# A change to a kernel

A Trainium2 kernel in Tile. Each change is traced through the code before it is run; then its result is given, and at the end why.

## The inputs

From the reference program:

~~~python
D_MODEL = 1024
BATCH = 1
SEQ = 1024
DEPTH = 1
MLA_HEADS = 8
QK_NOPE = 64
QK_ROPE = 32
V_DIM = 64
Q_LORA = 384
KV_LORA = 256
ROPE_BASE = 10000.0
Q_BLOCK = 128
MLA_OUT = MLA_HEADS * V_DIM
RWKV_HEADS = 8
RWKV_HEAD = 64
RWKV_DIM = RWKV_HEADS * RWKV_HEAD
DECAY_LORA = 64
AAA_LORA = 64
GATE_LORA = 128
LNX_EPS = 64e-5
N_DIR = 2
N_BRANCH = 2
MLA_IN = Q_LORA + KV_LORA + QK_ROPE
RWKV_IN = 3 * RWKV_DIM + N_DIR * DECAY_LORA + N_DIR * AAA_LORA + GATE_LORA
GATE_IN = N_BRANCH * D_MODEL
IN_DIM = MLA_IN + RWKV_IN + GATE_IN
N_GROUPS = 4
EXPERTS_PER_GROUP = 8
N_EXPERTS = N_GROUPS * EXPERTS_PER_GROUP
TOP_K = 2
D_EXPERT = 256
MOE_BLOCK = 128
NORM_EPS = 1e-6
DEPTH_2 = 2
N_MIXERS = 2
HEAD_DIM = 64
N_Q_HEADS = D_MODEL // HEAD_DIM
N_KV_HEADS = N_Q_HEADS // 4
GQA_GROUP = N_Q_HEADS // N_KV_HEADS
WINDOW = 128
BLOCK = 128
ROT_DIM = HEAD_DIM // 4
ROPE_THETA = 500000.0
LRU_WIDTH = D_MODEL
LRU_BLOCKS = 4
LRU_BLOCK_W = LRU_WIDTH // LRU_BLOCKS
CONV_WIDTH = 4
def setup_inputs(seed=0):
    out = dict(first_inputs(seed))
    for name, value in second_inputs(seed + 1).items():
        if name != "x":
            out[name + "_2"] = value
    return out
def setup_inputs(seed=0):
    import zlib
    import numpy as np
    out = dict(_drawn_inputs(seed))
    spreads = {}
    factors = {'q_norm_g': 8.0,
     'kv_norm_g': 8.0,
     'k_k': 62.824,
     'lnx_g': 29.592,
     'lnx_b': 29.685,
     'gate_b': 8.0,
     'router_group_b': 23.763,
     'router_expert_b': 27.484,
     'attn_sink_2': 64.0,
     'lru_b_rgate_2': 56.771,
     'lru_b_igate_2': 33.373,
     'w_up': 3.797,
     'a0': 4.512,
     'k_a': 6.872,
     'r_k': 3.189,
     'norm_ffn_g': 6.366}
    for name, (base, spread) in spreads.items():
        noise = np.random.default_rng([zlib.crc32(name.encode()), seed]).standard_normal(out[name].shape)
        drawn = base * np.exp(spread * noise) if base else spread * noise
        out[name] = __import__('jax').numpy.asarray(drawn.astype(out[name].dtype))
    for name, factor in factors.items():
        out[name] = (out[name] * factor).astype(out[name].dtype)
    return out
~~~

## The kernel

This version passes the check below. Parts that the changes do not touch are left out, as marked.

~~~python
from contextlib import ExitStack
import numpy as np
import concourse.bass as bass
import concourse.tile as tile
from concourse import mybir
F32 = mybir.dt.float32
F32R = mybir.dt.float32r
BF16 = mybir.dt.bfloat16
I32 = mybir.dt.int32
AF = mybir.ActivationFunctionType
OP = mybir.AluOpType
AX = mybir.AxisListType
T = 1024
D = 1024
KD = D // 128
NPAIR = 4
CH = 64
# ... lines 18 to 72 left out
def _vectors(i):
    cols, o = [], 0
    def add(name, a):
# ... lines 76 to 79 left out
        cols.append(a)
# ... lines 81 to 92 left out
def arrays(i):
# ... lines 94 to 101 left out
    order = list(range(1536, 1920))
    for p in range(4):
        for s in range(3):
            order += [512 * s + 128 * p + c for c in range(128)]
    idx = [RW0 + c for c in order] + list(range(640))
# ... lines 107 to 121 left out
    for h in range(8):
        n, r, w = wq[:, h, :64], wq[:, h, 64:], wq[:, h, sw]
        hq.append(np.concatenate([r, w, n] if h % 2 else [n, r, w], 1))
# ... lines 125 to 164 left out
    a["w13"] = _chunks(np.concatenate([i["w1"][0], i["w3"][0]], 2))
    a["w2"] = np.ascontiguousarray(i["w2"][0].reshape(32, 2, 128, 1024).transpose(0, 2, 1, 3)).reshape(32, 128, 2048)
    return a
class Prog:
    def __init__(self, tc, A):
        self.tc, self.nc, self.A = tc, tc.nc, A
    def consts(self, pool, temp):
        nc = self.nc
        tiles = []
        for p, n in ((temp, "cstb"), (pool, "cst")):
            t = p.tile([128, self.A[n].shape[1]], F32, name=n)
            nc.sync.dma_start(t, self.A[n])
            tiles.append(t)
# ... lines 178 to 214 left out
    def v(self, name, j=None):
        o, n = VOFF[name]
        if j is None:
            return self.vec[:, o:o + n]
        return self.vec[:, o + j:o + j + 1]
    def split(self, hi, lo, src):
        return self.nc.scalar.activation(hi, src, AF.Copy), self.nc.vector.tensor_sub(lo, src, hi.bitcast(F32))
# ... lines 222 to 233 left out
    def mm3(self, ps, lh, ll, rh, rl, first, last):
        t = self.nc.tensor
        t.matmul(ps, lh, rh, start=first, stop=False)
        t.matmul(ps, lh, rl, start=False, stop=False)
        t.matmul(ps, ll, rh, start=False, stop=last)
    def order(self, later, first):
        self.tc.add_manual_dep(later.ins, first.ins.name, mybir.DependencyInfo(
            mybir.DependencyClass.NoSync, mybir.DependencyReason.DATA), reason="one accumulation at a time")
# ... lines 242 to 264 left out
def s1(P, hpool, wpool, psum, dbg=None):
    nc, A = P.nc, P.A
# ... lines 267 to 281 left out
def z_tile(P, spool, psum, hT, m, use):
    nc = P.nc
    hh, hl = hT
    raw = spool.tile([128, KD, 128], F32, name="w_raw", bufs=1)
    nc.sync.dma_start(raw, P.A["w_in"][m].rearrange("p (k c) -> p k c", c=128))
    wh = spool.tile([128, KD, 128], F32R, name="w_hi")
    wl = spool.tile([128, KD, 128], F32R, name="w_lo")
    P.split(wh, wl, raw)
# ... lines 290 to 295 left out
def phase_a(P, zpool, spool, psum, hT, after=lambda j: None):
# ... lines 297 to 310 left out
    for m in range(37):
# ... lines 312 to 323 left out
        elif m < 20:
# ... lines 325 to 337 left out
            src = pt[:, 0:16].rearrange("p (b o) -> p b o", o=2)[:, :, 0]
            if j in (0, 3):
                nc.vector.tensor_copy(P.sms[:, w], src)
            else:
                nc.vector.tensor_add(P.sms[:, w], P.sms[:, w], src)
# ... lines 343 to 367 left out
class Rwkv:
    def __init__(self, P, pool, big, tmp, pc):
        self.P, self.pool, self.big, self.tmp, self.pc = P, pool, big, tmp, pc
# ... lines 371 to 379 left out
    def own(self, dram, pool, psw):
# ... lines 381 to 387 left out
        for b in range(4):
            t = pool.tile([128, NH, 128], F32, name=f"bd{b}", bufs=1)
            self.P.nc.gpsimd.memset(t, 0.0)
            self.bd.append(t)
    def ps(self, u=None):
        if not isinstance(u, int):
            return (self.pc if u is None else u).tile([128, 2, 512], F32, name="pc")[:, 0]
# ... lines 395 to 400 left out
    def load(self, name, src, g):
        t = self.t(name)
        self.P.nc.sync.dma_start(t, src[:, HT * g:HT * g + HT])
        return t
# ... lines 405 to 407 left out
    def stats(self, src, scale, u=None):
        P, nc, ps = self.P, self.P.nc, self.ps(u)
        for b in range(4):
            nc.tensor.matmul(ps[:, 2 * b:2 * b + 2], src[:, 128 * b:128 * b + 128], P.c("h2"), start=True, stop=True)
# ... lines 412 to 415 left out
        P, nc, ps = self.P, self.P.nc, self.ps(u)
# ... lines 417 to 422 left out
    def keys(self, p, g):
        P, nc, tmp = self.P, self.P.nc, self.tmp
        k = self.load("k", P.zr[3 * p + 1], g)
# ... lines 426 to 435 left out
        P, nc, ps = self.P, self.P.nc, self.ps(0)
# ... lines 437 to 455 left out
    def gram(self, lb, AR, da, mask, dr):
        P, nc = self.P, self.P.nc
        for g in range(2):
# ... lines 459 to 464 left out
            if mask is None:
# ... lines 466 to 469 left out
    def prep(self, p, d, g):
        P, nc, pool, tmp = self.P, self.P.nc, self.pp, self.pp
# ... lines 472 to 492 left out
        W = self.t("t0")
        nc.scalar.activation(W, cum, AF.Exp, scale=-CDEC)
# ... lines 495 to 497 left out
        k = self.load("k", P.zr[3 * p + 1], tg)
        kn = self.load("nkk", P.kn[p], tg)
# ... lines 500 to 505 left out
        r = self.load("r", P.zr[3 * p], tg)
# ... lines 507 to 521 left out
        v = self.load("v", P.zr[3 * p + 2], tg)
# ... lines 523 to 537 left out
    def inverse(self, p):
        P, nc, pool = self.P, self.P.nc, self.pp
# ... lines 540 to 546 left out
        at = lambda u, h, b: slice(32 * u + 16 * h + 8 * b, 32 * u + 16 * h + 8 * b + 8)
        for u in units:
            for h, b in part:
                nc.sync.dma_start(Ld[at(u, h, b)], L[u, rows(h, b), :, 32 * b:32 * b + 32].rearrange("j c t -> c j t"))
# ... lines 551 to 562 left out
        for u in units:
# ... lines 564 to 569 left out
            for x, t in ((0, Xn), (1, XT)):
                for h, b in part:
                    nc.sync.dma_start(t[rows(h, b), :, 32 * b:32 * b + 32], E[at(u, h, b), x].rearrange("c i j -> i c j"))
# ... lines 573 to 584 left out
    def finish(self, p, g, u=None):
        P, nc, tmp = self.P, self.P.nc, self.tmp
        y, y1 = self.load("y0", P.yd[p], g), self.load("y1", P.yd[4 + p], 1 - g)
# ... lines 588 to 600 left out
        ks, k1 = self.load("kds", P.kd[2 * p], g), self.load("kd1", P.kd[2 * p + 1], 1 - g)
        nc.vector.tensor_add(ks, ks, k1[:, ::-1])
        bo = self.load("r", P.zr[3 * p], g)
        v = self.load("v", P.zr[3 * p + 2], g)
        sg = self.load("sgd", P.sgd, g)
# ... lines 606 to 616 left out
def rwkv_chain(P, pool, psum, p):
# ... lines 618 to 621 left out
    def mm(ps, terms):
        last = [None, None]
        n = len(terms(0))
        for x in range(n):
            for u in U2:
                l, r = terms(u)[x]
                for h in range(2):
                    i = nc.tensor.matmul(ps[h2[h], h, 64 * u:64 * u + 64], l[h2[h]], r[h2[h]],
                                         start=(x == 0 and u == 0), stop=(x == n - 1), skip_group_check=True)
                    if last[h] is not None:
                        P.order(i, last[h])
# ... lines 633 to 636 left out
    for c in range(NCH):
# ... lines 638 to 642 left out
        A, Rr = (R[:, :, 128 * o + CH * m:128 * o + CH * m + CH] for m in range(2))
# ... lines 644 to 646 left out
        if S is not None:
# ... lines 648 to 652 left out
        mm(ps, lambda u: ([(A[:, u], S[:, u])] if S is not None else []) + [(LA[:, u], VT[:, u])])
# ... lines 654 to 658 left out
        if c < NCH - 1:
# ... lines 660 to 662 left out
            for h in range(2):
                src = ps[h2[h], h, 0:128].rearrange("p (u t) -> p u t", t=CH)
                if S is None:
                    nc.vector.tensor_copy(Sn[h2[h]], src)
                else:
                    nc.vector.tensor_add(Sn[h2[h]], src, SW[h2[h]])
        ps = pst()
        mm(ps, lambda u: ([(S[:, u], Rr[:, u])] if S is not None else []) + [(VT[:, u], MK[:, u]), (Ut[:, u], MB[:, u])])
# ... lines 671 to 676 left out
def mla(P, dram, pool, psum):
    nc, A = P.nc, P.A
    P.om = [dram.tile([128, T], F32, name=f"om{j}") for j in range(4)]
# ... lines 680 to 707 left out
    def keys(pr):
# ... lines 709 to 722 left out
        for g in range(2):
            ps = psum.tile([128, 4, 128], F32, name="pj", tag="pj")
            for b in range(4):
                bs = slice(128 * (4 * g + b), 128 * (4 * g + b) + 128)
                for k in range(2):
                    i = nc.tensor.matmul(ps[:, b], zk[:, k, bs], wv[:, k], start=(k == 0), stop=(k == 1))
                    if k == 0 and b:
                        P.order(i, last)
# ... lines 731 to 747 left out
    for h in range(8):
# ... lines 749 to 761 left out
            bs = slice(128 * (b % 4), 128 * (b % 4) + 128)
            S = psum.tile([128, 512], F32, name="S", bufs=MS)
            P.mm3(S, qh[:, bs], ql[:, bs], kh[:, s], kl[:, s], True, True)
            nc.vector.reduce_max(m[:, b, q:q + 1], S, axis=AX.X)
            nm = pool.tile([128, 1], F32, name="nm", bufs=4)
            nc.vector.tensor_scalar(nm, m[:, b, q:q + 1], -sc, None, op0=OP.mult)
            p = pool.tile([128, 512], F32, name="p", bufs=3)
            nc.scalar.activation(p, S, AF.Exp, bias=nm, scale=sc, accum_out=rs[:, b, q:q + 1])
            return p
        def flip(p, q):
            pp = psum.tile([128, 4, 128], F32, name="pt", bufs=MT)
            for k in range(4):
                nc.tensor.transpose(pp[:, k], p[:, 128 * k:128 * k + 128], P.c("ident"))
            pt = pool.tile([128, 4, 128], F32, name="pts", bufs=2)
            if q:
                nc.scalar.activation(pt, pp, AF.Copy)
            else:
                nc.vector.tensor_copy(pt, pp)
            return pt
        po = None
        def values(b, q, pt):
            nonlocal po, last
            if q == 0:
                po = psum.tile([128, 2, 64], F32, name="po", tag="pj")
            for k in range(4):
                i = nc.tensor.matmul(po[:, q], pt[:, k], V[:, 4 * q + k, 64 * par:64 * par + 64],
                                     start=(k == 0), stop=(k == 3))
                if q and k == 0:
                    P.order(i, last)
                last = i
            if q:
                nc.vector.tensor_copy(O2[:, b], po)
        last = None
        qq = [None]
        todo = [(b, q) for b in range(8) for q in range(2)]
        ps_, pts = {}, {}
        for n in range(len(todo) + 2):
            if n < len(todo):
                ps_[n] = score(*todo[n])
            if 0 <= n - 1 < len(todo):
                pts[n - 1] = flip(ps_.pop(n - 1), todo[n - 1][1])
            if n >= 2:
                values(*todo[n - 2], pts.pop(n - 2))
            if n == 4:
                nq = queries(h, 1)
            if n == 12 and h < 7:
                if par:
                    Vn = keys(pr + 1)
                nq = queries(h + 1, 0)
        mm = pool.tile([128, 8, 1], F32, name="mm", bufs=2)
        nc.vector.tensor_max(mm[:, :, 0], m[:, :, 0], m[:, :, 1])
        nc.vector.tensor_sub(m, m, mm.to_broadcast([128, 8, 2]))
        nc.scalar.activation(m, m, AF.Exp, scale=sc)
        nc.vector.tensor_mul(rs, rs, m)
        nc.vector.tensor_add(mm[:, :, 0], rs[:, :, 0], rs[:, :, 1])
        nc.vector.reciprocal(mm, mm)
        nc.vector.tensor_mul(m, m, mm.to_broadcast([128, 8, 2]))
        nc.vector.tensor_mul(O2, O2, m[:, :, :, None].to_broadcast([128, 8, 2, 64]))
        nc.vector.tensor_add(O[:, :, 64 * par:64 * par + 64], O2[:, :, 0], O2[:, :, 1])
        if par:
            for g in range(2):
                pp = psum.tile([128, 4, 128], F32, name="pj", tag="pj")
                for k in range(4):
                    nc.tensor.transpose(pp[:, k], O[:, 4 * g + k], P.c("ident"))
                ot = pool.tile([128, 512], F32, name="ot", bufs=1)
                nc.scalar.activation(ot, pp.rearrange("p a t -> p (a t)"), AF.Copy)
# ... lines 828 to 847 stand in the diff
        return tuple(t.rearrange("p (n c) -> p n c", n=n) for t in (hi, lo))
    def hold(self, free, n, act, dve):
        self.late = [()] * free + [(act, dve)] * n
def branch_out(P, W, pools, pb, psum, src, done):
    nc, A = P.nc, P.A
    opool, gpool, pool = pools
    for q in range(2):
        s = slice(512 * q, 512 * q + 512)
        oh = opool.tile([128, 8, 512], F32R, name="oh")
        ol = opool.tile([128, 8, 512], F32R, name="ol")
        for j in range(8):
            o = opool.tile([128, 512], F32, name="oraw", bufs=3)
            nc.sync.dma_start(o, src[j][:, s])
            P.split(oh[:, j], ol[:, j], o)
        mh = pool.tile([128, 8, 512], F32R, name="mh")
        ml = pool.tile([128, 8, 512], F32R, name="ml")
        for m2 in range(4):
            wh, wl = W(A["w_br"][m2], 16)
            for i in range(2):
                m = 2 * m2 + i
                p2 = []
                for br in range(2):
                    ps = pb.tile([128, 512], F32, name=f"br{br}", bufs=1 + br)
                    for k in range(4):
                        kk, x = 4 * br + k, 8 * i + 4 * br + k
                        P.mm3(ps, wh[:, x], wl[:, x], oh[:, kk], ol[:, kk], k == 0, k == 3)
                    p2.append(ps)
                t = []
                for br in range(2):
                    g = gpool.tile([128, 512], F32, name="gate", bufs=6)
                    nc.sync.dma_start(g, P.gt[8 * br + m][:, s])
                    nc.vector.scalar_tensor_tensor(g, g, 1.0, p2[br], op0=OP.add, op1=OP.mult)
                    t.append(g)
                nc.vector.tensor_add(t[0], t[0], t[1])
                nc.scalar.activation(mh[:, m], t[0], AF.Copy, scale=0.5)
                nc.vector.scalar_tensor_tensor(ml[:, m], t[0], 0.5, mh[:, m].bitcast(F32), op0=OP.mult,
                                               op1=OP.subtract)
        xs = []
        for n in range(2):
            w = [W(A["w_out"][2 * n + h], 4) for h in range(2)]
            for b in range(4):
                if n == 0:
                    x = pool.tile([128, D], F32, name="x1", bufs=5)
                    nc.sync.dma_start(x, A["x"][4 * q + b])
                    xs.append(x)
                bs = slice(128 * b, 128 * b + 128)
                ps = psum.tile([128, 512], F32, name="wo", bufs=2)
                for k in range(8):
                    wh, wl = w[k // 4]
                    P.mm3(ps, mh[:, k, bs], ml[:, k, bs], wh[:, k % 4], wl[:, k % 4], k == 0, k == 7)
                x = xs[b][:, 512 * n:512 * n + 512]
                nc.vector.tensor_add(x, x, ps)
                if n == 1:
                    done(4 * q + b, xs[b])
def row_scale(P, pool, x, g, bufs=2):
    nc = P.nc
    ss = pool.tile([128, 1], F32, name="n_ss", bufs=4)
    rs = pool.tile([128, 1], F32, name="n_rs", bufs=4)
    out = pool.tile([128, D], F32, name="n_out", bufs=bufs)
    nc.scalar.activation(out, x, AF.Square, accum_out=ss)
    nc.vector.tensor_scalar(ss, ss, 1.0 / D, 1e-6, op0=OP.mult, op1=OP.add)
    P.rsqrt1(pool, rs, ss)
    nc.vector.scalar_tensor_tensor(out, x, rs, g, op0=OP.mult, op1=OP.mult)
    return out
def transpose_rows(P, psum, x, dst):
    for g in range(2):
# ... lines 914 to 917 left out
class Moe1:
    def __init__(self, P, dram, keep, pool, psum):
        nc, A = P.nc, P.A
        self.P, self.pool, self.psum = P, pool, psum
# ... lines 922 to 936 left out
        P, nc = self.P, self.P.nc
# ... lines 938 to 946 left out
    def first(self, x, m, n, name):
        nc, sm = self.P.nc, self.sm
        oh = sm.tile([128, 8, n], F32, name=name)
        io = self.P.c("iota32")[:, None, 0:n].to_broadcast([128, 8, n])
        bc = lambda a: a[:, :, None].to_broadcast([128, 8, n])
        ix = sm.tile([128, 8], F32, name=name + "_ix")
        nc.vector.tensor_tensor(oh, x, bc(m), op=OP.is_lt)
        nc.vector.scalar_tensor_tensor(oh, oh, 64.0, io, op0=OP.mult, op1=OP.add)
        nc.vector.tensor_reduce(ix, oh, axis=AX.X, op=OP.min)
        nc.vector.tensor_tensor(oh, io, bc(ix), op=OP.is_equal)
        return oh
    def route(self, sm):
        P, nc, self.sm = self.P, self.P.nc, sm
# ... lines 960 to 964 left out
        goh = self.first(lgg, gm, 4, "goh")
# ... lines 966 to 976 left out
        oh0 = self.first(sel, m0, 8, "oh0")
        nc.vector.scalar_tensor_tensor(sel, oh0, -1e30, sel, op0=OP.mult, op1=OP.add)
        nc.vector.reduce_max(m1, sel, axis=AX.X)
        oh1 = self.first(sel, m1, 8, "oh1")
# ... lines 981 to 1011 left out
        nc.vector.tensor_single_scalar(ci, ci, 7, op=OP.arith_shift_right)
        xb, end = sm.tile([128, 32], F32, name="xb"), sm.tile([128, 32], F32, name="xend")
        nc.vector.tensor_scalar(xb, ci, 0.0, None, op0=OP.max)
        nc.vector.tensor_tensor_scan(end, P.c("one32"), xb, 0.0, op0=OP.mult, op1=OP.add)
        le = sm.tile([128, 16, 32], F32, name="le")
        nc.vector.tensor_tensor(le, end[:, None, :].to_broadcast([128, 16, 32]),
                                P.c("iota32")[:, 0:16, None].to_broadcast([128, 16, 32]), op=OP.is_le)
        ov = self.keep.tile([128, 2, 16], F32, name="m_ov")
        nc.vector.reduce_sum(ov[:, 0], le, axis=AX.X)
        nc.vector.tensor_mul(le, le, xb[:, None, :].to_broadcast([128, 16, 32]))
        nc.vector.reduce_sum(ov[:, 1], le, axis=AX.X)
        nc.vector.tensor_sub(ov[:, 1], P.c("iota32")[:, 0:16], ov[:, 1])
        nc.vector.tensor_scalar(ov[:, 1], ov[:, 1], 128.0, 128.0, op0=OP.mult, op1=OP.add)
        nc.vector.tensor_scalar(ov[:, 0], ov[:, 0], 31.0, None, op0=OP.min)
        self.ov = ov
        self.oi = self.keep.tile([1, 8], I32, name="m_oi")
        nc.vector.tensor_copy(self.oi, end[0:1, 31:32].to_broadcast([1, 8]))
    def fetch(self, pm, a1):
        P, nc, pool = self.P, self.P.nc, self.pool
        oh = pool.tile([128, 8, 128], BF16, name="m_oh", bufs=2)
        nc.vector.tensor_tensor(oh, P.iota1[:, None, :].to_broadcast([128, 8, 128]),
                                pm[:, :, None].to_broadcast([128, 8, 128]), op=OP.is_equal)
        ps = self.psum.tile([128, 512], F32, name="mi", bufs=1)
        for b in range(8):
            nc.tensor.matmul(ps[:, 0:6], oh[:, b], a1(b), start=(b == 0), stop=(b == 7))
        e = pool.tile([128, 1], F32, name="m_e", bufs=4)
        nc.vector.tensor_scalar(e, ps[:, 0:1], 0.5, 4096.0, op0=OP.is_lt, op1=OP.mult)
        sums = pool.tile([128, 2], F32, name="m_sums", bufs=4)
        nc.vector.reduce_sum(sums, ps[:, 0:6].rearrange("p (a c) -> p a c", c=3), axis=AX.X)
        ix = pool.tile([128, 1], I32, name="m_ix", bufs=4)
        nc.vector.scalar_tensor_tensor(ix, e, -1.0, sums[:, 0:1], op0=OP.add, op1=OP.add)
        xg = pool.tile([128, D], F32, name="m_xg", bufs=2)
        nc.gpsimd.memset(xg, 0.0)
        nc.gpsimd.indirect_dma_start(out=xg, out_offset=None, in_=self.h2,
                                     in_offset=bass.IndirectOffsetOnAxis(ap=ix[:, :1], axis=0),
                                     bounds_check=T - 1, oob_is_err=False)
        return ix, sums[:, 1:2], split_rows(P, pool, self.psum, xg)
    def expert(self, e):
        return self.fetch(self.pb[:, :, e], lambda b: self.a1[:, b, e])
    def hidden(self, xt, w):
        P, nc, pool = self.P, self.P.nc, self.pool
        xh, xl = xt
        ps = self.psum.tile([128, 512], F32, name="g1", bufs=2)
        for k in range(8):
            wh, wl = w[k // 4]
            P.mm3(ps, xh[:, k], xl[:, k], wh[:, k % 4], wl[:, k % 4], k == 0, k == 7)
        hid = pool.tile([128, 256], F32, name="m_hid", bufs=2)
        nc.scalar.activation(hid, ps[:, 0:256], AF.Silu)
        nc.vector.tensor_mul(hid, hid, ps[:, 256:512])
        return hid
    def output(self, hid, w, ix, gate):
        P, nc, pool = self.P, self.P.nc, self.pool
        pt = self.psum.tile([128, 4, 128], F32, name="th", bufs=1)
        for k in range(2):
            nc.tensor.transpose(pt[:, k], hid[:, 128 * k:128 * k + 128], P.c("ident"))
        hh, hl = (pool.tile([128, 2, 128], F32R, name=n, bufs=2) for n in ("m_hh", "m_hl"))
        P.split(hh, hl, pt[:, 0:2])
        wh, wl = w
        y = pool.tile([128, D], F32, name="m_y", bufs=2)
        for n in range(2):
            ps = self.psum.tile([128, 512], F32, name="g2", bufs=2)
            for k in range(2):
                P.mm3(ps, hh[:, k], hl[:, k], wh[:, 2 * k + n], wl[:, 2 * k + n], k == 0, k == 1)
            nc.scalar.activation(y[:, 512 * n:512 * n + 512], ps, AF.Copy, scale=gate)
        nc.gpsimd.indirect_dma_start(out=self.x1, out_offset=bass.IndirectOffsetOnAxis(ap=ix[:, :1], axis=0),
                                     in_=y, in_offset=None, bounds_check=T - 1, oob_is_err=False,
                                     compute_op=OP.add)
    def experts(self, W, dram):
        A = self.P.A
        first = lambda e: [W(A["w13"][e, j], 4) for j in range(2)]
        w, f, h = first(0), {0: self.expert(0)}, {}
        self.overflow(W, dram)
        for e in range(33):
            if e < 32:
                if e:
                    w = first(e)
                if e < 31:
                    f[e + 1] = self.expert(e + 1)
                ix, gate, xt = f.pop(e)
                h[e] = (self.hidden(xt, w), ix, gate)
            if e:
                hid, ix, gate = h.pop(e - 1)
                self.output(hid, W(A["w2"][e - 1], 4), ix, gate)
    def overflow(self, W, dram):
        P, nc, pool, A = self.P, self.P.nc, self.pool, self.P.A
        pmd, a1d = dram.tile([128, 8, 32], F32, name="m_pmd"), dram.tile([128, 8, 32, 6], BF16, name="m_a1d")
        ovd = dram.tile([128, 2, 16], F32, name="m_ovd")
        n = nc.values_load(self.oi[0:1, 0:1], min_val=0, max_val=15)
        with P.tc.For_i(0, n, 1) as j:
            nc.sync.dma_start(pmd, self.pm)
            nc.sync.dma_start(a1d, self.a1)
            nc.sync.dma_start(ovd, self.ov)
            o = pool.tile([128, 2], F32, name="o_ov", bufs=1)
            nc.sync.dma_start(o, ovd[:, 0:2, bass.ds(j, 1)].rearrange("p a o -> p (a o)"))
            oe = pool.tile([1, 8], I32, name="o_e", bufs=1)
            nc.vector.tensor_copy(oe, o[0:1, 0:1].to_broadcast([1, 8]))
            e = nc.values_load(oe[0:1, 0:1], min_val=0, max_val=31)
            pm = pool.tile([128, 8], F32, name="o_pm", bufs=1)
            nc.sync.dma_start(pm, pmd[:, :, bass.ds(e, 1)].rearrange("p b o -> p (b o)"))
            a1 = pool.tile([128, 8, 6], BF16, name="o_a1", bufs=1)
            nc.sync.dma_start(a1, a1d[:, :, bass.ds(e, 1)].rearrange("p b o c -> p b (o c)"))
            pb = pool.tile([128, 8], BF16, name="o_pb", bufs=1)
            nc.vector.tensor_scalar(pb, pm, o[:, 1:2], None, op0=OP.subtract)
            ix, gate, xt = self.fetch(pb, lambda b: a1[:, b])
            one = lambda a: a.rearrange("o p c -> (o p) c")
            w13 = A["w13"].rearrange("e j p c -> j e p c")
            w = [W(one(w13[i][bass.ds(e, 1)]), 4) for i in range(2)]
            hid = self.hidden(xt, w)
            self.output(hid, W(one(A["w2"][bass.ds(e, 1)]), 4), ix, gate)
    def combine(self, b):
        x = self.pool.tile([128, D], F32, name="m_x", bufs=6)
        self.P.nc.sync.dma_start(x, self.x1[128 * b:128 * b + 128])
        return x
def split_rows(P, pool, psum, x):
    xh, xl = (pool.tile([128, 8, 128], F32R, name=n, bufs=2) for n in ("xth", "xtl"))
    transpose_rows(P, psum, x, lambda g, ps: P.split(xh[:, 4 * g:4 * g + 4], xl[:, 4 * g:4 * g + 4], ps))
    return xh, xl
class Norm:
    def __init__(self, P, pool, keep, row):
        self.P, self.pool = P, pool
        self.g, self.b = (keep.tile([128, D], F32, name=f"ln_{n}") for n in "gb")
        for i, t in enumerate((self.g, self.b)):
            P.nc.sync.dma_start(t, P.A["rows"][row + i:row + i + 1].to_broadcast([128, D]))
    def __call__(self, x, out):
        P, nc, pool = self.P, self.P.nc, self.pool
        st = pool.tile([128, 2, 6], F32, name="ln_st", bufs=4)
        mv = pool.tile([128, 2], F32, name="ln_mv", bufs=4)
        for i in range(2):
            nc.vector.bn_stats(st[:, i], x[:, 512 * i:512 * i + 512])
        nc.vector.bn_aggr(mv, st)
        ve = pool.tile([128, 3], F32, name="ln_ve", bufs=4)
        nc.vector.tensor_scalar(ve[:, 0:1], mv[:, 1:2], 1e-5, None, op0=OP.add)
        P.rsqrt1(pool, ve[:, 1:2], ve[:, 0:1])
        nc.vector.scalar_tensor_tensor(ve[:, 2:3], mv[:, 0:1], -1.0, ve[:, 1:2], op0=OP.mult, op1=OP.mult)
        nc.scalar.activation(out, x, AF.Identity, scale=ve[:, 1:2], bias=ve[:, 2:3])
        nc.vector.tensor_mul(out, out, self.g)
        nc.vector.tensor_add(out, out, self.b)
def x_parts(pool):
    return tuple(pool.tile([128, 8, 8, 128], F32R, name=n) for n in ("xTh", "xTl"))
def attention(P, W, pool, psums, xT, xpool, qd):
    nc, A = P.nc, P.A
    pss, psum = psums
    xh, xl = xT
    tab = pool.tile([128, 8, 2, 16], F32, name="a_tab")
    nc.sync.dma_start(tab, A["rope2"])
    sink = pool.tile([128, 16], F32, name="a_sink")
    nc.sync.dma_start(sink, A["sink"].to_broadcast([128, 16]))
    nsink = pool.tile([128, 16], F32, name="a_nsink")
    nc.vector.tensor_scalar(nsink, sink, -1.0, None, op0=OP.mult)
    mask = pool.tile([128, 384], F32, name="a_mask")
    nc.sync.dma_start(mask, A["band"])
    kh, kl = (pool.tile([128, 4, T], F32R, name=n) for n in ("a_kh", "a_kl"))
# ... lines 1164 to 1203 left out
    class Unit:
# ... lines 1205 to 1238 left out
        def values(self, hd, pt):
# ... lines 1240 to 1242 left out
            for k, x in enumerate(self.kb):
                ins = nc.tensor.matmul(self.po[:, hd], pt[:, k], V[:, x, 64 * g:64 * g + 64], start=(k == 0),
                                       stop=(k == len(self.kb) - 1), skip_group_check=True)
                if self.last is not None:
                    P.order(ins, self.last)
# ... lines 1248 to 1261 left out
    for i in range(len(todo) + 5):
# ... lines 1263 to 1267 left out
        if 0 <= i - 1 < len(todo):
            b, n, hd = todo[i - 1]
            pts[i - 1] = unit[b, n].flip(hd, ps.pop(i - 1))
        if 0 <= i - 2 < len(todo):
            b, n, hd = todo[i - 2]
            unit[b, n].values(hd, pts.pop(i - 2))
        if 0 <= i - 5 < len(todo):
            b, n, hd = todo[i - 5]
            if hd == 7:
                unit.pop((b, n)).out()
    return oh, ol
def load_parts(P, xpool, pool, src):
    oh, ol = x_parts(xpool)
    for q in range(2):
        for j in range(8):
            o = pool.tile([128, 4, 128], F32, name="p_o", bufs=3)
            P.nc.sync.dma_start(o, src[j][:, 512 * q:512 * q + 512].rearrange("p (b t) -> p b t", t=128))
# ... lines 1285 to 1298 left out
    P.nc.vector.scalar_tensor_tensor(out, x, ALPHA, ps, op0=OP.mult, op1=OP.add)
class Moe2:
    def __init__(self, P, keep, pool, psum, layer, x, acc):
        nc, A = P.nc, P.A
        self.P, self.pool, self.psum, self.layer, self.x, self.acc = P, pool, psum, layer, x, acc
# ... lines 1304 to 1310 left out
        P, nc, pool = self.P, self.P.nc, self.pool
# ... lines 1312 to 1323 left out
        P, nc = self.P, self.P.nc
# ... lines 1325 to 1388 left out
        return act, nc.vector.scalar_tensor_tensor(self.pm, before(sel), 1.0, sel, op0=OP.add, op1=OP.mult)
    def fetch(self, e):
        P, nc, pool = self.P, self.P.nc, self.pool
# ... lines 1392 to 1397 left out
        ix = pool.tile([128, 1], I32, name="e_ix", bufs=4)
        sums = pool.tile([128, 2], F32, name="e_sums", bufs=4)
        nc.vector.reduce_sum(sums, ps[:, 0:6].rearrange("p (a c) -> p a c", c=3), axis=AX.X)
        nc.vector.tensor_copy(ix, sums[:, 0:1])
        xg = pool.tile([128, D], F32, name="e_xg", bufs=2)
        nc.gpsimd.indirect_dma_start(out=xg, out_offset=None, in_=self.x,
                                     in_offset=bass.IndirectOffsetOnAxis(ap=ix[:, :1], axis=0))
        return ix, sums[:, 1:2], split_rows(P, pool, self.psum, xg)
    def hidden(self, xt, wsrc, W, h):
        P, nc, pool = self.P, self.P.nc, self.pool
        xh, xl = xt
        pp = []
        for part in range(2):
# ... lines 1411 to 1416 left out
            pp.append(ps)
        hid = pool.tile([128, 512], F32, name="e_hid", bufs=2)
        nc.scalar.activation(hid, pp[0], AF.Silu)
        nc.vector.tensor_mul(hid, hid, pp[1])
        return hid
    def flip(self, hid):
        P, nc, pool = self.P, self.P.nc, self.pool
        pt = self.psum.tile([128, 4, 128], F32, name="tr", bufs=2)
        for k in range(4):
            nc.tensor.transpose(pt[:, k], hid[:, 128 * k:128 * k + 128], P.c("ident"))
# ... lines 1427 to 1429 left out
    def output(self, hT, wsrc, W, ix, gate):
        P, nc, pool = self.P, self.P.nc, self.pool
        y = pool.tile([128, D], F32, name="e_y", bufs=2)
        for n in range(2):
            ps = self.psum.tile([128, 512], F32, name="g2", bufs=2)
            for q in range(2):
                wh, wl = W(wsrc[2 * n + q], 4)
                hh, hl = hT[q]
                for k in range(4):
                    P.mm3(ps, hh[:, k], hl[:, k], wh[:, k], wl[:, k], q + k == 0, q + k == 4)
            nc.scalar.activation(y[:, 512 * n:512 * n + 512], ps, AF.Copy, scale=gate)
        nc.gpsimd.indirect_dma_start(out=self.acc, out_offset=bass.IndirectOffsetOnAxis(ap=ix[:, :1], axis=0),
                                     in_=y, in_offset=None, compute_op=OP.add)
    def experts(self, W):
        gu, dn = self.P.A["w_gu"][self.layer], self.P.A["w_dn"][self.layer]
        nxt = self.fetch(0)
        for e in range(16):
            ix, gate, xt = nxt
# ... lines 1448 to 1452 left out
            self.output(hT, dn[e], W, ix, gate)
def lru(P, W, pool, psz, psg, xT, ho):
    nc, A = P.nc, P.A
# ... lines 1456 to 1489 left out
    for n in range(4):
        w = W(A["lru_in"][2 * n], 16)
        xc, ch, cl = [], [], []
        for i in range(2):
# ... lines 1494 to 1506 left out
            xc.append(c)
            ch.append(h)
            cl.append(l)
        wg = W(A["lru_g"][n], 16)
        wi = W(A["lru_in"][2 * n + 1], 16)
        for i in range(2):
            m = 2 * n + i
            gate = []
            av, uv, qv = [], [], []
            for d in range(2):
                v = 8 * d + m
                act = []
                for g in range(2):
                    ps = psg.tile([128, 2, 512], F32, name="lg", bufs=2)
                    for k in range(2):
                        x = ((d * 2 + g) * 2 + k) * 2 + i
                        for q in range(2):
                            s = slice(512 * q, 512 * q + 512)
                            P.mm3(ps[:, q], wg[0][:, x], wg[1][:, x], ch[k][:, s], cl[k][:, s], k == 0, k == 1)
                    o = new("l_ri", 3)
                    nc.scalar.activation(o, ps.rearrange("p q t -> p (q t)"), AF.Tanh,
                                         bias=hb[:, 16 * g + v:16 * g + v + 1], scale=0.5)
                    act.append(o)
                r, ig = act
                a = new("l_a", 2)
                nc.scalar.activation(a, r, AF.Exp, scale=ns[:, v:v + 1], bias=ns[:, v:v + 1])
                nc.scalar.activation(r, r, AF.Tanh, scale=sp[:, v:v + 1], bias=sp[:, v:v + 1])
                a2 = new("l_a2", 2)
                nc.scalar.activation(a2, a, AF.Square)
                nc.vector.scalar_tensor_tensor(a2, a2, 1.0, r, op0=OP.add, op1=OP.mult)
                nc.vector.scalar_tensor_tensor(ig, ig, 1.0, xc[i], op0=OP.add, op1=OP.mult)
                av.append(a)
                qv.append(a2)
                uv.append(ig)
            for d in range(2):
                nc.scalar.activation(qv[d], qv[d], AF.Sqrt)
                e = 0 if d == 0 else T - 1
                nc.vector.memset(qv[d][:, e:e + 1], 1.0)
                nc.vector.scalar_tensor_tensor(uv[d], uv[d], 0.5, qv[d], op0=OP.mult, op1=OP.mult)
                rv = (lambda x: x) if d == 0 else (lambda x: x[:, ::-1])
                nc.vector.tensor_tensor_scan(rv(qv[d]), rv(av[d]), rv(uv[d]), 0.0, op0=OP.mult, op1=OP.add)
            nc.vector.tensor_add(qv[0], qv[0], qv[1])
            ge = new("l_ge", 2)
            nc.scalar.activation(ge, project(wi, i), AF.Gelu_apprx_tanh)
            nc.vector.tensor_mul(qv[0], qv[0], ge)
            nc.sync.dma_start(ho[m], qv[0])
def program(nc, tc, A, out):
    P = Prog(tc, A)
    PS, DR = bass.MemoryType.PSUM, bass.MemoryType.DRAM
    def pools(es):
        return lambda name, bufs=1, **k: es.enter_context(
            tc.tile_pool(name=name, bufs=bufs, reuse_waits="tile", **k))
    with ExitStack() as es:
        pool = pools(es)
        dram = es.enter_context(tc.tile_pool(name="dram", bufs=1, space=DR))
        cp = pool("const")
        orw = [dram.tile([128, T], F32, name=f"orw{j}") for j in range(4)]
        with ExitStack() as e:
            P.consts(cp, pools(e)("constb", side="right"))
            branches(P, dram, orw)
        W = Stream(P, pool("raw", 2), pool("parts", 3))
        with ExitStack() as e:
            p = pools(e)
            mk = p("m1keep")
            with ExitStack() as e2:
                p2 = pools(e2)
                s4, pb, ps = [p2(f"s4{x}") for x in "ogx"], p2("psb", space=PS), p2("ps4", space=PS)
                M = Moe1(P, dram, mk, p2("m1rows"), ps)
# ... lines 1575 to 1581 stand in the diff
                W.less()
            xs = [dram.tile([T, D], F32, name=f"xs{l}") for l in range(2)]
            ao = [dram.tile([128, T], F32, name=f"ao{j}") for j in range(8)]
            xe = ExitStack()
            xp = pools(xe)("xT", side="right")
            xT = x_parts(xp)
            with ExitStack() as e2:
                p2 = pools(e2)
                M.pool, ps = p2("m1c", side="right"), p2("psc", space=PS, side="right")
                nc.sync.dma_start(M.g, A["rows"][1:2].to_broadcast([128, D]))
                for b in range(8):
                    x = row_scale(P, M.pool, M.combine(b), M.g, 4)
                    to_columns(P, ps, x, xT, b, xs[0])
        for layer in range(2):
            src = xs[layer]
            w_o = A["lru_out" if layer else "w_o"]
            xm, acc, yd = (dram.tile([T, D], F32, name=f"{n}{layer}") for n in ("xm", "acc", "yd"))
            rows = lambda t, b: t[128 * b:128 * b + 128]
            with ExitStack() as e:
                p = pools(e)
                if layer == 0:
                    qd = dram.tile([16, 128, 2, 4, 128], F32, name="qd")
                    ap, psq = p("att"), p("psq", space=PS, side="right")
                    o = attention(P, W, ap, (p("pss", space=PS), p("psa", space=PS)), xT, xp, qd)
                    def spill(n, b, ps):
                        s = slice(512 * n, 512 * n + 512)
                        x = ap.tile([128, 512], F32, name="p_xh", bufs=2)
                        nc.sync.dma_start(x, rows(src, b)[:, s])
                        residual(P, x, x, ps)
                        nc.sync.dma_start(rows(yd, b)[:, s], x)
                    project_out(P, W, o, psq, 0, w_o, spill)
                else:
                    lru(P, W, p("lru"), p("psz", space=PS), p("psg", space=PS), xT, ao)
            with ExitStack() as e:
                p = pools(e)
                M = Moe2(P, p("m2keep"), None, None, layer, xm, acc)
                with ExitStack() as e2:
                    p2 = pools(e2)
                    M.pool, M.psum = p2("m2rows"), p2("psr", space=PS)
                    norm = Norm(P, M.pool, M.pool, 2 + 4 * layer)
                    ys = {}
                    def done(b):
                        x = M.pool.tile([128, D], F32, name="ln_o", bufs=2)
                        norm(ys.pop(b), x)
                        M.rows(b, x)
                    def direct(n, b, ps):
                        s = slice(512 * n, 512 * n + 512)
                        if n == 0:
                            ys[b] = M.pool.tile([128, D], F32, name="p_x", bufs=5)
                            nc.sync.dma_start(ys[b], rows(src, b))
                        residual(P, ys[b][:, s], ys[b][:, s], ps)
                        if n:
                            done(b)
                    if layer == 0:
                        for b in range(4):
                            ys[b] = M.pool.tile([128, D], F32, name="p_x", bufs=5)
                            nc.sync.dma_start(ys[b], rows(yd, b))
                            done(b)
                    else:
                        o = load_parts(P, xp, M.pool, ao)
                        project_out(P, W, o, M.psum, 0, w_o, direct)
                    project_out(P, W, o, M.psum, 1, w_o, direct)
# ... lines 1644 to 1650 stand in the diff
                    M.pool, M.psum = p2("m2"), p2("psm2", space=PS)
                    M.experts(W)
                    W.less()
                with ExitStack() as e2:
                    p2 = pools(e2)
                    if layer == 0:
                        xe = ExitStack()
                        xp = pools(xe)("xT", side="right")
                        xT = x_parts(xp)
                    fp, ps = p2("m2f", side="right"), p2("psf", space=PS, side="right")
                    norm = Norm(P, fp, fp, 4 + 4 * layer)
                    for b in range(8):
                        y, x = (fp.tile([128, D], F32, name=n, bufs=4) for n in ("f_y", "f_x"))
                        nc.sync.dma_start(y, acc[128 * b:128 * b + 128])
                        norm(y, x)
                        if layer == 0:
                            to_columns(P, ps, x, xT, b, xs[1])
                        else:
                            nc.sync.dma_start(out[b], x)
def to_columns(P, psum, x, xT, b, rows):
    P.nc.sync.dma_start(rows[128 * b:128 * b + 128], x)
    transpose_rows(P, psum, x, lambda g, ps: P.split(xT[0][:, b, 4 * g:4 * g + 4], xT[1][:, b, 4 * g:4 * g + 4], ps))
def branches(P, dram, orw):
    nc, tc = P.nc, P.tc
    PS = bass.MemoryType.PSUM
    def pools(e):
        return lambda name, bufs=1, **k: e.enter_context(
            tc.tile_pool(name=name, bufs=bufs, reuse_waits="tile", **k))
    with ExitStack() as e:
        right = pools(e)
        p = lambda name, bufs=1, **k: right(name, bufs, side="right", **k)
        P.keep(p("keep"), dram)
        ch, pc = p("ch"), p("pc", space=PS)
        R = Rwkv(P, p("rp"), p("big"), p("tmp", 1), pc)
        def after(m):
            if m in (5, 8, 11, 14):
                j = (m - 5) // 3
                for g in range(2):
                    R.keys(j, g)
                if j:
                    pair(j - 1)
            if m == 16:
                pair(3)
                R.inverse(3)
                finish(0, 0)
                own.close()
                R.big, pc3 = p("fin"), p("pc3", space=PS)
                rwkv_chain(P, p("ch3"), pc3, 3)
                finish(1)
                finish(2)
                finish(3, pc3)
        def pair(j):
            for g in range(2):
                for d in range(2):
                    R.prep(j, d, g)
                    if (g, d) == (0, 0) and j:
                        R.inverse(j - 1)
                        rwkv_chain(P, ch, pc, j - 1)
        def finish(j, u=None):
            for g in range(2):
                nc.sync.dma_start(orw[j][:, HT * g:HT * g + HT], R.finish(j, g, u))
        own = ExitStack()
        po = pools(own)
        R.own(dram, po("prep", side="right"), [po(f"pw{i}", n, space=PS, side="right") for i, n in enumerate(PW)])
        with ExitStack() as e2:
            p2 = pools(e2)
            zps, hp = p2("zps", 2, space=PS), p2("hp")
            with tc.tile_pool(name="s1p", bufs=1) as sp1:
                hT = s1(P, hp, sp1, zps)
            phase_a(P, p2("zp", 2), p2("sp", 2), zps, hT, after)
        with ExitStack() as e2:
            p2 = pools(e2)
            mla(P, dram, p2("ml"), p2("m1", space=PS))
def kernel(**inputs):
# ... lines 1725 to 1728 left out
    A = {k[3:]: nc.dram_tensor(k, v.shape, mybir.dt.from_np(v.dtype), kind="ExternalInput").ap()
# ... lines 1730 to 1735 left out
~~~

## The check

Each version is built for the chip and then run in the instruction-level simulator with its race detector on. The run must end, and the outputs must be finite and agree with the reference within bounds. A version can fail by a data race, a semaphore race, a deadlock, NaN or inf, wrong values, a read of memory that it has not written, or a refusal by the build. The simulator fills memory that was never written with NaN and refuses most reads of bytes that still belong to an earlier tile. Tile gives a tile its slot at its first write; tiles of one tag take their slots in the order in which the code first writes them, while other ready work may be reordered; a deadlock over slots is found when the kernel is built.

## Change 1, to the kernel above

~~~diff
--- before.py
+++ after.py
@@ -828,20 +828,18 @@
                 nc.sync.dma_start(P.om[pr][:, 512 * g:512 * g + 512], ot)
 class Stream:
     def __init__(self, P, raw, parts):
-        self.P, self.raw, self.parts, self.n, self.late = P, [raw], [parts], 0, []
-    def more(self, raw, parts):
-        self.raw.append(raw)
-        self.parts.append(parts)
+        self.P, self.pools, self.parts, self.n, self.late = P, [raw, raw], parts, 0, []
+    def more(self, raw, n):
+        self.pools += [raw] * n
+        self.n = 2
     def less(self):
-        self.raw.pop()
-        self.parts.pop()
+        self.pools = self.pools[0:2]
     def __call__(self, src, n):
-        i = self.n % len(self.raw)
+        raw = self.pools[self.n % len(self.pools)].tile([128, 2048], F32, name="wraw")
         self.n += 1
-        raw = self.raw[i].tile([128, 2048], F32, name="wraw")
         self.P.nc.sync.dma_start(raw, src)
-        hi = self.parts[i].tile([128, 2048], F32R, name="whi")
-        lo = self.parts[i].tile([128, 2048], F32R, name="wlo")
+        hi = self.parts.tile([128, 2048], F32R, name="whi")
+        lo = self.parts.tile([128, 2048], F32R, name="wlo")
         parts = self.P.split(hi, lo, raw)
         for i, first in zip(parts, self.late.pop(0) if self.late else ()):
             self.P.order(i, first)
@@ -1575,7 +1573,7 @@
                 branch_out(P, W, s4, pb, ps, P.om + orw, M.rows)
             with ExitStack() as e2:
                 p2 = pools(e2)
-                W.more(p2("raw2", 2), p2("parts2", 3))
+                W.more(p2("raw2", 8), 8)
                 M.pool, M.psum = p2("m1"), p2("psm1", space=PS)
                 M.route(p2("m1sm"))
                 M.experts(W, dram)
@@ -1644,7 +1642,7 @@
                     xe.close()
                     xe = ExitStack()
                     xw = pools(xe)
-                    W.more(xw("raw2", 2, side="right"), xw("parts2", 3, side="right"))
+                    W.more(xw("raw2", 8, side="right"), 8)
                     W.hold(2, 8, *M.select(p2("m2sm")))
                 with xe, ExitStack() as e2:
                     p2 = pools(e2)
~~~

### Trace

**Step 1. The hunks.**
- `Stream.__init__`: `raw` and `parts` were one-element lists. Now `self.pools` is `[raw, raw]` and `self.parts` is a single pool.
- `more(raw, n)`: appends one raw pool n times and sets `self.n = 2`. It no longer takes a parts pool.
- `less`: keeps the first two entries of the list.
- `__call__`: the `wraw` pool comes from `self.n % len(self.pools)`. `whi` and `wlo` always come from the one `parts` pool.
- Moe1 call site: `W.more(p2("raw2", 8), 8)` replaces a raw pool of 2 and a parts pool of 3.
- Moe2 call site: the same, on the right side.

**Step 2. SBUF bytes.** A `[128, 2048]` tile of 4-byte elements is 8,192 bytes per partition. Before, `raw2` and `parts2` took 2·8,192 + 3·(8,192 + 8,192) = 65,536 bytes. After, `raw2` takes 8·8,192 = 65,536 bytes. Both call sites keep the same total, so space is settled by equality.

**Step 3. The raw rotation.** After `more`, `len(self.pools)` is 2 + 8 = 10 and `self.n` is 2. Calls 1 to 8 pick indices 2 to 9, all `raw2`, filling its eight slots. Calls 9 and 10 pick indices 0 and 1, the two slots of `raw`. Call 11 returns to `raw2`, to the slot of call 1. Is a raw tile held long? Its readers are only `P.split(hi, lo, raw)`: an activation and a `tensor_sub` in the same call. Release therefore depends on the hi and lo tiles getting their slots, and on nothing else. After `less` the list is `[raw, raw]`, and any `self.n` modulo 2 selects `raw`. The index is always valid.

**Step 4. Operands.** The names `wraw`, `whi` and `wlo`, the shapes and the dtypes are unchanged. The DMA goes from `src` in DRAM to SBUF. The split reads SBUF and writes SBUF on ScalarE and VectorE. Each `raw` is fully written by its DMA before the split reads it. No new engine operand appears.

**Step 5. How many parts are live: the branch phase.** The creation line is `W = Stream(P, pool("raw", 2), pool("parts", 3))`, and the diff does not touch it. So `whi` has three slots and `wlo` has three. `branch_out` holds one part for `w_br` and two for `w_out` (`w = [W(A["w_out"][2 * n + h], 4) for h in range(2)]`). Two held and one ahead make three. Outside the `more` windows the stream had one parts pool of 3 before as well, so the count there is the same.

**Step 6. Moe1, static loop.** `first(e)` makes two parts, read by `self.hidden(xt, w)`. Then `W(A["w2"][e - 1], 4)` makes a third, read by `output`. At e = 1, the parts are `w13[1,0]`, `w13[1,1]` and `w2[0]`. The next `first(2)` reuses the slots freed by `hidden(1)`, whose matmuls precede it in the code. At e = 32 only `w2[31]` is taken. Three slots serve this loop from e = 1 on.

**Step 7. Moe1, what comes before the loop.** `experts` begins `w, f, h = first(0), {0: self.expert(0)}, {}` and then `self.overflow(W, dram)`. At e = 0 the guard `if e: w = first(e)` does not fire, so `hidden(xt, w)` at e = 0 reads the parts made by the opening `first(0)`. These two are therefore live throughout `overflow`. How many parts does `overflow` take on top of them?

**Step 8. Slots by hand through `overflow`.** Its body, inside `with P.tc.For_i(0, n, 1) as j:`, makes `w = [W(one(w13[i][bass.ds(e, 1)]), 4) for i in range(2)]`, then `hidden`, then `self.output(hid, W(one(A["w2"]...), 4), ix, gate)`.
- Before the phase, the `branch_out` parts are all released by matmuls already in the code.
- `first(0)`, j = 0: `whi` slot A.
- `first(0)`, j = 1: `whi` slot B.
- Loop body, w13 i = 0: `whi` slot C.
- Loop body, w13 i = 1: needs a fourth slot.

Who can free one? Slot C's tile is read by the loop body's `hidden`. In each k the `P.mm3` uses `w[k // 4]`, so k = 4 to 7 need the i = 1 part, which has no slot. `hidden` comes after both W calls, and its second half cannot run. Even its first half, k = 0 to 3, could free C only if the scheduler ran those matmuls before the i = 1 split; that possibility needs its own step. Slots A and B are read by `hidden` at e = 0, which stands after the `For_i`.

**Step 9. Could slot C be freed early?** Correction to the last point of step 8: matmuls k = 0 to 3 read only the i = 0 part, so they may be ready before the i = 1 split and could release C. The i = 1 part would then take C. That part is read at k = 4 to 7 and released, and the w2 part would take C after it. So the loop body is not shown blocked by `hidden` needing both halves at once. The question becomes whether a release may precede an allocation that the code writes earlier. Slot release depends on all accessors of the tile, and other ready work may be reordered while a first write waits. With one free slot, the body could on that reading be threaded: split i = 0, matmuls 0 to 3, split i = 1, matmuls 4 to 7, split w2, output. The strict count needs five slots and three exist, but the minimum by reordering is three: A, B and C.

**Step 10. Does the threading hold against the in-order tags?** First writes keep their order: i = 0, i = 1, w2. Each waits only for a release by matmuls that need `xt`, not a later part. `xt` comes from `fetch`, written before. The `g1`, `th` and `g2` PSUM tiles and `m_hid` wait for nothing in `parts`. Raw tiles wait only for their split. `self.late` is empty here, so no ordering edge is added. On trip 2 the back edge has drained everything, and C is free again. Thus no cycle closes inside the body on the printed lines, provided the scheduler lets ready matmuls pass a blocked split. They are on TensorE, while the splits are on ScalarE and VectorE, so no engine queue order forbids it.

**Step 11. After the loop.** At e = 0, `hidden` reads A and B. `expert(1)` needs no parts. At e = 1, `first(1)` takes C and then A or B, both releasable. No cycle.

**Step 12. Moe2.** `W.hold(2, 8, ...)` leaves the first two calls free and orders the next eight splits behind the two `select` instructions. Calls 1 and 2 take two slots; call 3 takes the third after `select`. Call 4 waits for matmuls of expert 0. Does `select` need a part? Its arguments are built in `select(p2("m2sm"))`, before any of those calls, so no edge leads back. The W calls in `hidden` are left out; in `output` each part is consumed by four matmul groups before the next. The `self.n = 2` reset gives eight `raw2` prefetches.

**Step 13. Weighing.** No data race, uninitialised read or space growth appears; Tile makes the slot-reuse waits. The riskiest new access is the loop body's second `whi` first write while `first(0)` holds two of three slots. The line that closes it is `wh, wl = w[k // 4]`, which frees the first part after k = 3, if the scheduler passes the blocked split. If it does not, the build finds a slot deadlock in `overflow`. The forecast is a pass, with that deadlock as the main rival.

Verdict before the run: it passes the check (chance of passing: 64 in 100).

### Result

The version deadlocked.

~~~text
DeadlockException: Deadlock detected!
Tile wraw_15454 (needed by I-15455, InstDMACopy from kernel.py::840) is waiting for a slot of tag 'wraw' (without tag= or offset=, a tile's tag is its name) of pool 'raw' (bufs=2); all of that tag's slots are held by wraw_15115, wraw_15121.
Tile whi_14867 (needed by I-14788, BassTileLoopBlock from kernel.py::1098) is waiting for a slot of tag 'whi' (without tag= or offset=, a tile's tag is its name) of pool 'parts' (bufs=3); only 2 of that tag's slots are held (by whi_14723, whi_14729), but this control-flow block can't start until as many are free as its body uses.
If the tiles on a line above must be live at the same time, raise bufs= for their tag or give some of them another tag.
  line 1730, in kernel: with tile.TileContext(nc, schedule_with_timeline_sim=True) as tc:
~~~

## Trying a fix

Step 8 found it, and step 13 kept it as the rival: `whi_14723` and `whi_14729` are slots A and B of `parts` (bufs=3), and block I-14788 is `overflow`'s loop, which step 9 threads but which claims its slots before starting. The `wraw` line follows from that stall.

~~~diff
--- before.py
+++ after.py
@@ -1078,6 +1078,7 @@
         A = self.P.A
         first = lambda e: [W(A["w13"][e, j], 4) for j in range(2)]
-        w, f, h = first(0), {0: self.expert(0)}, {}
+        f, h = {0: self.expert(0)}, {}
         self.overflow(W, dram)
+        w = first(0)
         for e in range(33):
             if e < 32:
~~~

Only the parts of `branch_out` precede the loop now, and their matmuls do not depend on it, so all three slots can come free for the body's three calls. `first(0)` then reuses them, and the static loop needs three. No bytes are added, and the `raw2` rotation stays. The remaining risk is a second slot fault in Moe2, whose calls in `hidden` are left out and which now also has three slots instead of six. Chance of passing: 85 in 100.

The patched version passed the check.

The run confirms that the block starts once no part of `first(0)` is held across it, and that no second slot fault follows in Moe2 under this check; the patched version was not run on a chip. The patch cures the fault for the check. The single parts pool and the `raw2` rotation stay. It gives up placing expert 0's `w13` loads and splits ahead of `overflow`. The printed lines show no other `For_i` to mend.

## Why change 1 failed

The rule comes from the message: the block "can't start until as many are free as its body uses". The body makes three `whi` tiles, and the readers of the two that are held stand behind the block.

Before the change, `self.parts[i]` alternated between two pools of three. `first(0)` put one tile in each, leaving two free in each, and the body put two in one and one in the other.

On a chip. The build stops while the instructions are being ordered, so no program exists and nothing reaches a chip.

The trace in hindsight. Steps 7 and 8 reached the place. Steps 9 and 10 then dismissed it: they assumed that the body could start with slot C alone and recycle it, and step 13 rested the verdict on whether "the scheduler passes the blocked split". A `For_i` is admitted as one block, with its slots reserved beforehand, so freeing a slot inside the body cannot help it start.

The printed code offered a check: count each pool's slots at the block's start in both versions. Before, one was held and at most two were needed of three in each pool. After, two are held of three and the body makes three. That shortfall came from removing the `parts2` pool, which step 2 treated only as an equal byte total. The patched version makes the count fit by order alone: none held, three needed of three, and no slot added.

Step 3 also went too far in saying that raw release depends on "nothing else" than parts slots: `self.late` adds ordering edges to the Moe2 splits, as step 12 itself describes.

To carry over. When a change merges or shrinks tile pools, or moves the making or the last use of a tile across a loop, count for each `For_i` and each tag the slots already held by tiles that the body does not use and whose last reader must run after the loop, and, where any are held, require the rest to cover, before it starts, all the slots for the tiles that the body makes.
